# Conv layer: depthwise-tap matmuls, tile finishing and layer-norm statistics moved one channel tile later

A Trainium2 kernel in raw Bass, reviewed for correctness before it was run.

## The reference

~~~python
import math
import jax, jax.numpy as jnp
from jax import lax
import numpy as np
D_MODEL = 1024
BATCH = 1
SEQ = 512
DEPTH = 2
DEC_BATCH = 8
DEC_SEQ = 1
PAST_LEN = 512
PAGE_SIZE = 128
N_MIXERS = 2
N_HEADS = 16
HEAD_DIM = D_MODEL // N_HEADS
D_FF = 2816
CONV_WIDTH = 31
D_PLE = 256
Q_BLOCK = 128
RMS_EPS = 1e-6
LN_EPS = 1e-5
LOGIT_BIAS_INIT = -7.0
N_ATTN_LAYERS = (DEPTH + 1) // 2
N_CONV_LAYERS = DEPTH // 2
kernel_name = "stickbreaking_conformer_macaron_step"
def rmsnorm(x, g):
    xf = x.astype(jnp.float32)
    y = xf * lax.rsqrt(jnp.mean(xf * xf, axis=-1, keepdims=True) + RMS_EPS) * g.astype(jnp.float32)
    return y.astype(x.dtype)
def layernorm(x, g, b):
    xf = x.astype(jnp.float32)
    mu = jnp.mean(xf, axis=-1, keepdims=True)
    var = jnp.mean(jnp.square(xf - mu), axis=-1, keepdims=True)
    y = (xf - mu) * lax.rsqrt(var + LN_EPS) * g.astype(jnp.float32) + b.astype(jnp.float32)
    return y.astype(x.dtype)
def swiglu(h, wg, wu, wd):
    return (jax.nn.silu(h @ wg) * (h @ wu)) @ wd
def qkv_project(h, w_qkv, q_gain, k_gain):
    B, T, _ = h.shape
    qkv = (h @ w_qkv).reshape(B, T, 3, N_HEADS, HEAD_DIM)
    q = rmsnorm(qkv[:, :, 0], q_gain)
    k = rmsnorm(qkv[:, :, 1], k_gain)
    return q, k, qkv[:, :, 2]
def sb_attend(q, k, v, bias, q_pos, k_pos):
    scale = 1.0 / math.sqrt(q.shape[-1])
    z = jnp.einsum('bqhd,bkhd->bhqk', q, k).astype(jnp.float32) * scale \
        + bias.astype(jnp.float32)[None, :, None, None]
    mask = k_pos[None, :] < q_pos[:, None]
    log_not = jnp.where(mask, jax.nn.log_sigmoid(-z), 0.0)
    after = lax.cumsum(log_not, axis=3, reverse=True) - log_not
    a = jnp.where(mask, jnp.exp(jax.nn.log_sigmoid(z) + after), 0.0)
    return jnp.einsum('bhqk,bkhd->bqhd', a.astype(v.dtype), v)
def sb_prompt(q, k, v, bias):
    B, T, H, Dh = q.shape
    nb = T // Q_BLOCK
    qb = q.reshape(B, nb, Q_BLOCK, H, Dh).transpose(1, 0, 2, 3, 4)
    pos = jnp.arange(T, dtype=jnp.int32)
    posb = pos.reshape(nb, Q_BLOCK)
    ob = lax.map(lambda a: sb_attend(a[0], k, v, bias, a[1], pos), (qb, posb))
    return ob.transpose(1, 0, 2, 3, 4).reshape(B, T, H, Dh)
def conv_module(h, buf, w_in, w_dw, b_dw, ln_g, ln_b, w_out):
    u = h @ w_in
    g = u[..., :D_MODEL] * jax.nn.sigmoid(u[..., D_MODEL:])
    xc = jnp.concatenate([buf.astype(g.dtype), g], axis=1)
    y = lax.conv_general_dilated(xc, w_dw[:, None, :].astype(xc.dtype), window_strides=(1,),
                                 padding='VALID', dimension_numbers=('NWC', 'WIO', 'NWC'),
                                 feature_group_count=D_MODEL) + b_dw
    y = jax.nn.silu(layernorm(y, ln_g, ln_b))
    return y @ w_out, xc[:, -(CONV_WIDTH - 1):]
def setup_inputs(seed: int = 0) -> dict:
    key = jax.random.key(seed)
    ks = iter(jax.random.split(key, 48))
    f32 = jnp.float32
    def nrm(shape, scale):
        return jax.random.normal(next(ks), shape, f32) * scale
    def gain(shape):
        return 1.0 + 0.05 * jax.random.normal(next(ks), shape, f32)
    n_pages = PAST_LEN // PAGE_SIZE
    n_used = DEC_BATCH * n_pages
    n_phys = n_used + max(1, n_used // 4)
    page_table = jax.random.permutation(next(ks), n_phys)[:n_used].reshape(DEC_BATCH, n_pages).astype(jnp.int32)
    return {
        "x_prompt": nrm((BATCH, SEQ, D_MODEL), 1.0),
        "x_sample": nrm((DEC_BATCH, DEC_SEQ, D_MODEL), 1.0),
        "cache_k": nrm((N_ATTN_LAYERS, n_phys, PAGE_SIZE, N_HEADS, HEAD_DIM), 1.0),
        "cache_v": nrm((N_ATTN_LAYERS, n_phys, PAGE_SIZE, N_HEADS, HEAD_DIM), 1.0),
        "state_conv": nrm((N_CONV_LAYERS, DEC_BATCH, CONV_WIDTH - 1, D_MODEL), 0.5),
        "page_table": page_table,
        "p_prompt": nrm((DEPTH, BATCH, SEQ, D_PLE), 1.0),
        "p_sample": nrm((DEPTH, DEC_BATCH, DEC_SEQ, D_PLE), 1.0),
        "norm_ffn1": gain((DEPTH, D_MODEL)),
        "ffn1_wg": nrm((DEPTH, D_MODEL, D_FF), D_MODEL ** -0.5),
        "ffn1_wu": nrm((DEPTH, D_MODEL, D_FF), D_MODEL ** -0.5),
        "ffn1_wd": nrm((DEPTH, D_FF, D_MODEL), D_FF ** -0.5),
        "norm_mix": gain((DEPTH, D_MODEL)),
        "attn_w_qkv": nrm((N_ATTN_LAYERS, D_MODEL, 3 * D_MODEL), D_MODEL ** -0.5),
        "attn_q_norm": gain((N_ATTN_LAYERS, HEAD_DIM)),
        "attn_k_norm": gain((N_ATTN_LAYERS, HEAD_DIM)),
        "attn_logit_bias": LOGIT_BIAS_INIT + nrm((N_ATTN_LAYERS, N_HEADS), 0.1),
        "attn_w_o": nrm((N_ATTN_LAYERS, D_MODEL, D_MODEL), D_MODEL ** -0.5),
        "conv_w_in": nrm((N_CONV_LAYERS, D_MODEL, 2 * D_MODEL), D_MODEL ** -0.5),
        "conv_w_dw": nrm((N_CONV_LAYERS, CONV_WIDTH, D_MODEL), CONV_WIDTH ** -0.5),
        "conv_b_dw": nrm((N_CONV_LAYERS, D_MODEL), 0.02),
        "conv_ln_g": gain((N_CONV_LAYERS, D_MODEL)),
        "conv_ln_b": nrm((N_CONV_LAYERS, D_MODEL), 0.02),
        "conv_w_out": nrm((N_CONV_LAYERS, D_MODEL, D_MODEL), D_MODEL ** -0.5),
        "norm_ffn2": gain((DEPTH, D_MODEL)),
        "ffn2_wg": nrm((DEPTH, D_MODEL, D_FF), D_MODEL ** -0.5),
        "ffn2_wu": nrm((DEPTH, D_MODEL, D_FF), D_MODEL ** -0.5),
        "ffn2_wd": nrm((DEPTH, D_FF, D_MODEL), D_FF ** -0.5),
        "norm_ple": gain((DEPTH, D_MODEL)),
        "ple_w_gate": nrm((DEPTH, D_MODEL, D_MODEL), D_MODEL ** -0.5),
        "ple_w_proj": nrm((DEPTH, D_PLE, D_MODEL), D_PLE ** -0.5),
    }
def reference(x_prompt, x_sample, cache_k, cache_v, state_conv, page_table, p_prompt, p_sample,
              norm_ffn1, ffn1_wg, ffn1_wu, ffn1_wd, norm_mix,
              attn_w_qkv, attn_q_norm, attn_k_norm, attn_logit_bias, attn_w_o,
              conv_w_in, conv_w_dw, conv_b_dw, conv_ln_g, conv_ln_b, conv_w_out,
              norm_ffn2, ffn2_wg, ffn2_wu, ffn2_wd, norm_ple, ple_w_gate, ple_w_proj):
    xp, xs = x_prompt, x_sample
    Bp, Tp, _ = xp.shape
    Bs, Ts, _ = xs.shape
    kp_l, vp_l, ks_l, vs_l, cp_l, cs_l = [], [], [], [], [], []
    for i in range(DEPTH):
        xp = xp + 0.5 * swiglu(rmsnorm(xp, norm_ffn1[i]), ffn1_wg[i], ffn1_wu[i], ffn1_wd[i])
        xs = xs + 0.5 * swiglu(rmsnorm(xs, norm_ffn1[i]), ffn1_wg[i], ffn1_wu[i], ffn1_wd[i])
        hp = rmsnorm(xp, norm_mix[i])
        hs = rmsnorm(xs, norm_mix[i])
        j = i // N_MIXERS
        if i % N_MIXERS == 0:
            bias = attn_logit_bias[j]
            qp, kp, vp = qkv_project(hp, attn_w_qkv[j], attn_q_norm[j], attn_k_norm[j])
            op = sb_prompt(qp, kp, vp, bias)
            qs, ks_, vs = qkv_project(hs, attn_w_qkv[j], attn_q_norm[j], attn_k_norm[j])
            past_k = cache_k[j][page_table].reshape(Bs, -1, N_HEADS, HEAD_DIM).astype(ks_.dtype)
            past_v = cache_v[j][page_table].reshape(Bs, -1, N_HEADS, HEAD_DIM).astype(vs.dtype)
            past = past_k.shape[1]
            k_all = jnp.concatenate([past_k, ks_], axis=1)
            v_all = jnp.concatenate([past_v, vs], axis=1)
            q_pos = past + jnp.arange(Ts, dtype=jnp.int32)
            k_pos = jnp.arange(past + Ts, dtype=jnp.int32)
            os_ = sb_attend(qs, k_all, v_all, bias, q_pos, k_pos)
            xp = xp + op.reshape(Bp, Tp, D_MODEL) @ attn_w_o[j]
            xs = xs + os_.reshape(Bs, Ts, D_MODEL) @ attn_w_o[j]
            kp_l.append(kp); vp_l.append(vp); ks_l.append(ks_); vs_l.append(vs)
        else:
            zero_buf = jnp.zeros((Bp, CONV_WIDTH - 1, D_MODEL), hp.dtype)
            mp, bufp = conv_module(hp, zero_buf, conv_w_in[j], conv_w_dw[j], conv_b_dw[j],
                                   conv_ln_g[j], conv_ln_b[j], conv_w_out[j])
            ms, bufs = conv_module(hs, state_conv[j], conv_w_in[j], conv_w_dw[j], conv_b_dw[j],
                                   conv_ln_g[j], conv_ln_b[j], conv_w_out[j])
            xp = xp + mp
            xs = xs + ms
            cp_l.append(bufp); cs_l.append(bufs)
        xp = xp + 0.5 * swiglu(rmsnorm(xp, norm_ffn2[i]), ffn2_wg[i], ffn2_wu[i], ffn2_wd[i])
        xs = xs + 0.5 * swiglu(rmsnorm(xs, norm_ffn2[i]), ffn2_wg[i], ffn2_wu[i], ffn2_wd[i])
        xp = xp + jax.nn.sigmoid(rmsnorm(xp, norm_ple[i]) @ ple_w_gate[i]) * (p_prompt[i].astype(xp.dtype) @ ple_w_proj[i])
        xs = xs + jax.nn.sigmoid(rmsnorm(xs, norm_ple[i]) @ ple_w_gate[i]) * (p_sample[i].astype(xs.dtype) @ ple_w_proj[i])
    new_k_prompt = jnp.stack(kp_l)
    new_v_prompt = jnp.stack(vp_l)
    new_k_sample = jnp.stack(ks_l)
    new_v_sample = jnp.stack(vs_l)
    new_conv_prompt = jnp.stack(cp_l)
    new_conv_sample = jnp.stack(cs_l)
    return (xp, xs, new_k_prompt, new_v_prompt, new_k_sample, new_v_sample, new_conv_prompt, new_conv_sample)
_drawn_inputs = setup_inputs
def setup_inputs(seed=0):
    import zlib
    import numpy as np
    out = dict(_drawn_inputs(seed))
    spreads = {}
    factors = {'attn_q_norm': 64.0,
     'attn_logit_bias': 64.0,
     'conv_b_dw': 3.374,
     'conv_ln_b': 6.621,
     'norm_ple': 4.886,
     'cache_v': 8.0,
     'attn_w_o': 8.0}
    for name, (base, spread) in spreads.items():
        noise = np.random.default_rng([zlib.crc32(name.encode()), seed]).standard_normal(out[name].shape)
        drawn = base * np.exp(spread * noise) if base else spread * noise
        out[name] = __import__('jax').numpy.asarray(drawn.astype(out[name].dtype))
    for name, factor in factors.items():
        out[name] = (out[name] * factor).astype(out[name].dtype)
    return out
~~~

## The kernel before

This version passed the check below.

Parts that the change does not touch are left out, as marked.

~~~python
from contextlib import ExitStack
import concourse.bass as bass
from concourse import mybir
F32 = mybir.dt.float32
F32R = mybir.dt.float32r
BF16 = mybir.dt.bfloat16
I32 = mybir.dt.int32
ACT = mybir.ActivationFunctionType
ALU = mybir.AluOpType
AX = mybir.AxisListType
ds = bass.ds
P = 128
D = 1024
KD = D // P
FF = 2816
KF = FF // P
KH = KF // 2
TP = 512
NT = TP // P
NS = 8
T = TP + NS
HALF = T // 2
NH = 16
HD = 64
NP = KD
PG = 4
UNITS = 5
TAPS = 31
PAD = TAPS - 1
GROUPS = 7
TAPS_PE = 4 * GROUPS
Q = 32
GW = TP + 4 * (GROUPS - 1)
DP = 256
KP = DP // P
EPS = 1e-6
LN_EPS = 1e-5
SLAB = KH * P
LOG_EXP = "natural_log_exp_and_others"
SIGMOIDS = "sigmoid_and_others"
NORMS = ("norm_ffn1", "norm_mix", "norm_ffn2", "norm_ple")
VECS = 11 * KD
def build(nc, io):
    ctx = ExitStack()
    with ctx:
        def sb(name, shape, dt=F32):
            return ctx.enter_context(nc.sbuf_tensor(name, shape, dt))
        def sem(name):
            return ctx.enter_context(nc.semaphore(name))
# ... lines 50 to 80 left out
        def phase_memory(*specs):
            with ExitStack() as stack:
                return [stack.enter_context(nc.sbuf_tensor(n, s, d)) for n, s, d in specs]
# ... lines 84 to 106 left out
        ps = ctx.enter_context(nc.psum_tensor("ps", [P, 4, 2, 512], F32))
# ... lines 108 to 115 left out
        taps_rows = nc.dram_tensor("taps_rows", (P, 4 * KD * GROUPS), F32, kind="Internal").ap()
        diag_rows = nc.dram_tensor("diag_rows", (KD, P, 4 * GROUPS * Q), F32, kind="Internal").ap()
        g_rows = nc.dram_tensor("g_rows", (2, P, PAD + TP), F32, kind="Internal").ap()
        y_sum, d_sum, dev = sumsq, log_ms, s_prod
        q_rows = nc.dram_tensor("q_rows", (NS, D), F32, kind="Internal").ap()
# ... lines 121 to 418 left out
        L = at["load", 0]
# ... lines 420 to 473 left out
        def load_pe(pe):
# ... lines 475 to 486 left out
            R = TAPS * KD // 2
# ... lines 488 to 557 left out
        M = at["mix", 0]
# ... lines 559 to 598 left out
        UNIT = (((0, 3, 0),), ((1, 3, 0),), ((0, 2, 0), (0, 0, 3 * P)), ((1, 2, 0), (1, 0, 3 * P)),
                ((0, 1, 0), (1, 1, 2 * P)))
        TURNED = UNITS + 1
        OS = TURNED + UNITS
        OUT = OS + 1
        USES = OUT + 1
# ... lines 605 to 1269 left out
                    if on_gpsimd(b, g):
                        pool.wait_ge(k_cache_in[g], 16 * b + 16)
                        pool.tensor_tensor(kc[:, g, :], kc[:, g, :], q_bc, ALU.mult).then_inc(kp_ok, 1)
        C = at["mix", 1]
        state_in = sem("state_in")
        state_mm = sem("state_mm")
        state_ok = sem("state_ok")
        g_ok = sem("g_ok")
        g4_in = [sem("g4_in0"), sem("g4_in1")]
        diag4_ok = sem("diag4_ok")
        diag_rows_in = sem("diag_rows_in")
        diag4_in = [sem(f"diag4_in{k}") for k in range(KD)]
        taps_mm = sem("taps_mm")
        own_ok = sem("own_ok")
        y_ok = sem("y_ok")
        sum_ok = sem("sum_ok")
        st_prod = sem("st_prod")
        ys_ok = sem("ys_ok")
        ln_mm = sem("ln_mm")
        yc_ok = sem("yc_ok")
        ysq_ok = sem("ysq_ok")
        var_ok = sem("var_ok")
        yn_ok = sem("yn_ok")
        c_fn = sem("c_fn")
        c_hi_ok = sem("c_hi_ok")
        c_lo_ok = sem("c_lo_ok")
        tail_mm = sem("tail_mm")
        tail_ok = sem("tail_ok")
        conv_out = sem("conv_out")
        early_mm = sem("early_mm")
        mean_ok = sem("mean_ok")
        def conv_sp(sp):
            n0 = C["slab"]
            def both(k):
                for c in range(2):
                    src = io["conv_w_in"][0].rearrange("(k p) f -> p k f", p=P)[:, :, ds(c * D + k * P, P)]
                    load_slab(sp, n0 + 2 * k + c, c, src, KD)
            def shifted(k):
                sp.wait_ge(g_ok, 2 * k + 1)
                if k >= 2:
                    sp.wait_ge(taps_mm, k - 1)
                sp.dma_start(g_rows[k % 2], g_pad[:, k % 2, :]).then_inc(g_rows_in, 16)
                sp.wait_ge(g_rows_in, 16 * k + 16)
                for j in range(4):
                    sp.dma_start(g4[j * Q:(j + 1) * Q, k % 2, :, :],
                                 g_rows[k % 2].rearrange("(g c) t -> c g t", g=4)[:, :, j:j + GW]).then_inc(g4_in[k % 2], 16)
            def diag_back(k):
                sp.dma_start(diag4[:, k, :, :, :].rearrange("p g i c -> p (g i c)"), diag_rows[k]).then_inc(diag4_in[k], 16)
            both(0)
            both(1)
            sp.wait_ge(slab_used, n0)
            sp.wait_ge(diag_rows_in, 16 * KD)
            diag_back(0)
            diag_back(1)
            sp.dma_start(st_rows[:, :, :], io["state_conv"][0].rearrange("(a b) w f -> a (b w) f", a=2).rearrange(
                "a r f -> r a f")).then_inc(state_in, 16)
            both(2)
            shifted(0)
            sp.wait_ge(state_in, 16)
            for b in range(NS // 2):
                rows = st_rows[b * PAD + 1:(b + 1) * PAD, :, :]
                out = io["new_conv_sample"][0].rearrange("(a b) w f -> b w a f", a=2)
                both(b + 3)
                diag_back(b + 2)
                sp.dma_start(out[b, 0:PAD - 1, :, :], rows).then_inc(conv_out, 16)
                shifted(b + 1)
            both(KD - 1)
            for k in range(KD - 3, KD):
                if k < KD - 1:
                    diag_back(k + 1)
                shifted(k)
        def conv_tail_sp(sp):
            sp.wait_ge(tail_ok, 1)
            sp.dma_start(io["new_conv_prompt"][0, 0], cv_tok[0:PAD, :]).then_inc(conv_out, 16)
            sp.dma_start(io["new_conv_sample"][0, :, PAD - 1, :], cv_tok[PAD:, :]).then_inc(conv_out, 16)
        def conv_pe(pe):
            n0, t0 = C["slab"], C["tile"]
            def tile(k, c, wait_h=False):
                pe.wait_ge(slab_lo, n0 + 2 * k + c + 1)
                pe.wait_ge(evac, t0 + 2 * k + c - 1)
                wait_k = (lambda k: pe.wait_ge(h_lo_ok, C["xt"] - KD + k + 1)) if wait_h else None
                products(pe, slot(c), c, 0, range(KD), h_hi, h_lo, 0, True, True, wait_k).then_inc(slab_used, 1)
            def taps_pe(k):
                pe.wait_ge(g4_in[k % 2], 64 * (k // 2 + 1))
                pe.wait_ge(diag4_in[k], 16)
                if k < 2:
                    pe.wait_ge(state_ok, 3)
                else:
                    pe.wait_ge(y_ok, k - 1)
                for i in range(GROUPS):
                    for g in range(4):
                        ins = pe.matmul(ps[g * Q:(g + 1) * Q, 3, k % 2, :], diag4[:, k, g, i, :],
                                        g4[:, k % 2, g, 4 * i:4 * i + TP], start=i == 0, stop=i == GROUPS - 1)
                ins.then_inc(taps_mm, 1)
            def across(s, src, first=True, last=True):
                for b in range(2):
                    ins = pe.matmul(slot(s)[:, b, :], ones[:, :], src[:, b * HALF:(b + 1) * HALF], start=first, stop=last)
                if last:
                    ins.then_inc(ln_mm, 1)
            tile(0, 0, True)
            pe.wait_ge(evac, t0)
            stat_pe(pe, C)
            tile(0, 1)
            tile(1, 0)
            pe.wait_ge(state_in, 16)
            R = 4 * PAD
            for s in range(2):
                if s:
                    pe.wait_ge(rms_ok, C["norm"] + 1)
                for k in range(s * 4, s * 4 + 4):
                    for a in range(2):
                        ins = pe.transpose(ps[:, 2 + s, k // 2 % 2, (k % 2) * 2 * R + a * R:(k % 2) * 2 * R + (a + 1) * R],
                                           st_rows[:, a, k * P:(k + 1) * P], ident[0:R, 0:R])
                ins.then_inc(state_mm, 1)
            tile(1, 1)
            taps_pe(0)
            for k in range(2, KD):
                tile(k, 0)
                tile(k, 1)
                if k == 5:
                    pe.wait_ge(y_sum_ok, 4)
                    across(2, y_sum)
                taps_pe(k - 1)
            pe.wait_ge(g_ok, 2 * KD)
            pe.wait_ge(evac, t0 + 2 * KD)
            for k in range(KD):
                ins = pe.transpose(ps[0:PAD + NS, 0, k // 4, k % 4 * P:(k % 4 + 1) * P], g_last[:, k, :], ident[:, :])
            ins.then_inc(tail_mm, 1)
            pe.wait_ge(mean_4_ok, 1)
            pe.wait_ge(y_sum_ok, KD - 1)
            across(2, y_sum, True, False)
            taps_pe(KD - 1)
            pe.wait_ge(d_sum_ok, KD - 1)
            across(1, d_sum, True, False)
            pe.wait_ge(y_ok, KD)
            across(2, y[:, KD - 1, :], False, True)
            pe.wait_ge(ysq_ok, KD)
            across(1, square[:, (KD - 1) % 2, :], False, True)
        CO = at["mixout", 1]
        def conv_out_sp(sp):
            w = io["conv_w_out"][0]
            for s in range(4):
                sp.wait_ge(slab_lo, CO["slab"] + s - 1)
                sp.dma_start(w_raw[:, s % 2, 0:D].rearrange("p (k c) -> p k c", k=2),
                             w.rearrange("(k p) f -> p k f", p=P)[:, 2 * s:2 * s + 2, 0:4 * P]).then_inc(slab_in[s % 2], 16)
            for m in range(4, KD):
                load_slab(sp, CO["slab"] + m, m % 2, slab_src(w, m), KD)
        def conv_out_pe(pe):
            n0, t0 = CO["slab"], CO["tile"]
            pe.wait_ge(tail_ok, 1)
            def add(s, kk, m):
                return products(pe, slot(m), s % 2, (kk * 4 + m) * P, range(1), c_hi, c_lo, 2 * s + kk,
                                s == 0 and kk == 0, s == 3 and kk == 1)
            for s in range(3):
                pe.wait_ge(slab_lo, n0 + s + 1)
                for kk in range(2):
                    pe.wait_ge(c_lo_ok, 2 * s + kk + 1)
                    for m in range(4):
                        ins = add(s, kk, m)
                ins.then_inc(slab_used, 1)
            pe.wait_ge(slab_lo, n0 + 4)
            pe.wait_ge(c_lo_ok, KD)
            for m in range(4):
                for kk in range(2):
                    ins = add(3, kk, m)
                ins.then_inc(early_mm if m < 3 else slab_used, 1)
            for m in range(4, KD):
                pe.wait_ge(slab_lo, n0 + m + 1)
                pe.wait_ge(evac, t0 + (m - 3 if m < 6 else m - 1))
                products(pe, slot(m % 2), m % 2, 0, range(KD), c_hi, c_lo, 0, True, True).then_inc(slab_used, 1)
        def conv_out_act(act):
            n0 = CO["slab"]
            def post(m):
                x_post_act(act, CO, 1, 2, m, m % 2)
            for m in range(2, 5):
                split_hi(act, n0 + m, (n0 + m) // 2, m % 2)
            post(0)
            post(1)
            split_hi(act, n0 + 5, (n0 + 5) // 2, 1)
            post(2)
            post(3)
            for m in range(6, KD):
                split_hi(act, n0 + m, (n0 + m) // 2, m % 2)
                post(m - 2)
        def conv_out_dve(dve):
            n0 = CO["slab"]
            def add(m):
                if m < 3:
                    dve.wait_ge(early_mm, m + 1)
                else:
                    dve.wait_ge(slab_used, n0 + m + 1)
                s = m if m < 4 else m % 2
                xm = halves(x[:, m, :])
                dve.tensor_tensor(xm, slot(s), xm, ALU.add).then_inc(evac, 1)
            for m in range(2, 5):
                split_lo(dve, n0 + m, m % 2)
            add(0)
            add(1)
            x_post_dve(dve, CO, 1, 2, 0)
            add(2)
            x_post_dve(dve, CO, 1, 2, 1)
            add(3)
            split_lo(dve, n0 + 5, 1)
            x_post_dve(dve, CO, 1, 2, 2)
            x_post_dve(dve, CO, 1, 2, 3)
            for m in range(6, KD):
                split_lo(dve, n0 + m, m % 2)
                add(m - 2)
                x_post_dve(dve, CO, 1, 2, m - 2)
        DEVS = {k: {5: (0, 1), 6: (2, 3, 4), 7: (5, 6)}.get(k, ()) for k in range(KD)}
        def conv_act(act, prev):
            n0 = C["slab"]
            for j in range(2):
                split_hi(act, n0 + j, n0 // 2, j)
                prev(j)
            def sigmoid(k):
                act.wait_ge(evac, C["tile"] + 2 * k + 2)
                act.activation(s_act[:, :], s_gate[:, :], ACT.Sigmoid).then_inc(act_fn, 1)
            for j in range(2):
                split_hi(act, n0 + 2 + j, n0 // 2 + 1, j)
                if j == 0:
                    stat_act(act, C)
            def squared(k):
                act.wait_ge(dev_ok, k + 1)
                if k >= 2:
                    act.wait_ge(d_sum_ok, k - 1)
                act.activation(square[:, k % 2, :], dev[:, :], ACT.Square).then_inc(ysq_ok, 1)
            sigmoid(0)
            for k in range(1, KD):
                if k < KD - 1:
                    for j in range(2):
                        split_hi(act, n0 + 2 * k + 2 + j, n0 // 2 + k + 1, j)
                sigmoid(k)
                for d in DEVS[k]:
                    squared(d)
            for j in range(2):
                split_hi(act, CO["slab"] + j, CO["slab"] // 2, j)
            act.wait_ge(tail_mm, 1)
            act.activation(cv_tok[:, :], ps[0:PAD + NS, 0, :, :].rearrange("p b t -> p (b t)"), ACT.Copy).then_inc(tail_ok, 1)
            act.preload_act_table_set(LOG_EXP)
            squared(KD - 1)
            act.wait_ge(off_ok, 1)
            act.activation(s_act[:, :], dev[:, :], ACT.Square).then_inc(off_ok, 1)
            act.wait_ge(off_ok, 3)
            act.activation(s_gate[:, :], s_gate[:, :], ACT.Ln, bias=eps[:, 1:2]).then_inc(var_ok, 1)
            act.wait_ge(var_ok, 1)
            act.activation(s_up[:, :], s_gate[:, :], ACT.Exp, scale=-0.5).then_inc(var_ok, 1)
            for k in range(KD):
                act.wait_ge(yn_ok, k + 1)
                act.activation(y[:, k, :], y[:, k, :], ACT.Silu, scale=gains[:, 9 * KD + k:9 * KD + k + 1],
                               bias=gains[:, 10 * KD + k:10 * KD + k + 1]).then_inc(c_fn, 1)
                act.wait_ge(c_fn, k + 1)
                act.activation(c_hi[:, k, :], y[:, k, :], ACT.Copy).then_inc(c_hi_ok, 1)
        def conv_dve(dve, prev_evac, prev_lo):
            n0, t0 = C["slab"], C["tile"]
            for j in range(2):
                prev_evac(j)
                split_lo(dve, n0 + j, j)
                prev_lo(j)
            dve.memset(g_pad[:, :, 0:PAD], 0.0).then_inc(state_ok, 1)
            dve.wait_ge(rms_ok, C["norm"] + 1)
            def state():
                for s in range(2):
                    dve.wait_ge(state_mm, s + 1)
                    for b in range(2):
                        ins = dve.tensor_copy(st[:, s * 4 + b * 2:s * 4 + b * 2 + 2, :, :],
                                              ps[:, 2 + s, b, 0:2 * NS * PAD].rearrange("p (k b w) -> p k b w", k=2, b=NS))
                    ins.then_inc(state_ok, 1)
            def state_sum():
                dve.wait_ge(state_ok, 3)
                dve.tensor_tensor(st[:, :, :, :], st[:, :, :, :],
                                  taps[:, 0:PAD * KD].rearrange("p (w k) -> p k w", k=KD).unsqueeze(2).broadcast_to(
                                      [P, KD, NS, PAD]), ALU.mult).then_inc(st_prod, 1)
                dve.wait_ge(st_prod, 1)
                dve.tensor_reduce(y[:, :, TP:T], st[:, :, :, :], AX.X, ALU.add).then_inc(ys_ok, 1)
                dve.wait_ge(ys_ok, 1)
                dve.tensor_tensor(y[:, :, TP:T], y[:, :, TP:T], gains[:, 8 * KD:9 * KD].unsqueeze(2).broadcast_to(
                    [P, KD, NS]), ALU.add).then_inc(ys_ok, 1)
            def tap(w, k):
                return taps[:, w * KD + k:w * KD + k + 1]
            def gated(k):
                dve.wait_ge(act_fn, C["fn"] + k + 1)
                if k >= 2:
                    dve.wait_ge(g_rows_in, 16 * (k - 1))
                dve.tensor_tensor(g_pad[:, k % 2, PAD:PAD + TP], s_up[:, 0:TP], s_act[:, 0:TP], ALU.mult).then_inc(g_ok, 1)
                dve.tensor_tensor(g_last[:, k, :], s_up[:, TP - PAD:T], s_act[:, TP - PAD:T], ALU.mult).then_inc(g_ok, 1)
            def deviation(k):
                dve.wait_ge(mean_4_ok, 1)
                dve.wait_ge(y_ok, k + 1)
                if k:
                    dve.wait_ge(ysq_ok, k)
                dve.tensor_tensor(dev[:, :], y[:, k, :], mean_4[:, :], ALU.subtract).then_inc(dev_ok, 1)
            def own_taps(k):
                o0 = (TAPS - TAPS_PE) * k
                for i, w in enumerate(range(TAPS_PE, TAPS)):
                    acc = (own_a, own_b)[i % 2][:, k % 2, :]
                    src = g_pad[:, k % 2, w:w + TP]
                    if i < 2:
                        dve.wait_ge(g_ok, 2 * k + 1)
                        ins = dve.tensor_scalar(acc, src, tap(w, k), gains[:, 8 * KD + k:8 * KD + k + 1] if i == 0 else None,
                                                ALU.mult, *((ALU.add,) if i == 0 else ()))
                    else:
                        dve.wait_ge(own_ok, o0 + i - 1)
                        ins = dve.scalar_tensor_tensor(acc, src, tap(w, k), acc, ALU.mult, ALU.add)
                    ins.then_inc(own_ok, 1)
            def finish(k):
                o1 = (TAPS - TAPS_PE) * (k + 1)
                dve.wait_ge(taps_mm, k + 1)
                dve.wait_ge(own_ok, o1 - 1)
                dve.tensor_tensor(own_b[:, k % 2, :], own_b[:, k % 2, :], ps[:, 3, k % 2, :], ALU.add).then_inc(sum_ok, 1)
                dve.wait_ge(g_ok, 2 * k + 2)
                dve.wait_ge(ys_ok, 2)
                dve.scalar_tensor_tensor(y[:, k, TP:T], g_last[:, k, PAD:], tap(PAD, k), y[:, k, TP:T], ALU.mult, ALU.add)
                dve.wait_ge(sum_ok, k + 1)
                dve.wait_ge(own_ok, o1)
                dve.tensor_tensor(y[:, k, 0:TP], own_a[:, k % 2, :], own_b[:, k % 2, :], ALU.add).then_inc(y_ok, 1)
            scaled(dve, s_up[:, :], 0, n0)
            split_lo(dve, n0 + 2, 0)
            scaled(dve, s_gate[:, :], 1, n0 + 1)
            split_lo(dve, n0 + 3, 1)
            gated(0)
            state()
            for k in range(1, KD):
                dve.wait_ge(g_ok, 2 * k)
                scaled(dve, s_up[:, :], 0, n0 + 2 * k)
                if k < KD - 1:
                    split_lo(dve, n0 + 2 * k + 2, 0)
                own_taps(k - 1)
                scaled(dve, s_gate[:, :], 1, n0 + 2 * k + 1)
                if k < KD - 1:
                    split_lo(dve, n0 + 2 * k + 3, 1)
                gated(k)
                if k == 1:
                    state_sum()
                finish(k - 1)
                if k == 5:
                    dve.wait_ge(ln_mm, 1)
                    dve.tensor_scalar(halves(mean_4[:, :]), slot(2), 2.0 / D, None, ALU.mult).then_inc(mean_4_ok, 1)
                for d in DEVS[k]:
                    deviation(d)
            own_taps(KD - 1)
            for j in range(2):
                split_lo(dve, CO["slab"] + j, j)
            finish(KD - 1)
            deviation(KD - 1)
            dve.wait_ge(ln_mm, 2)
            dve.wait_ge(ysq_ok, KD)
            dve.scalar_tensor_tensor(halves(dev[:, :]), slot(2), 1.0 / D, halves(mean_4[:, :]),
                                     ALU.mult, ALU.subtract).then_inc(off_ok, 1)
            def centred(k):
                dve.wait_ge(dev_ok, k + 1)
                if k < KD - 1:
                    dve.wait_ge(y_sum_ok, k + 1)
                if k < 5:
                    yk = halves(y[:, k, :])
                    dve.scalar_tensor_tensor(yk, slot(2), 1.0 / D, yk, ALU.mult, ALU.subtract).then_inc(yc_ok, 1)
                else:
                    dve.wait_ge(mean_ok, 1)
                    dve.tensor_tensor(y[:, k, :], dev[:, :], y[:, k, :], ALU.subtract).then_inc(yc_ok, 1)
            for k in range(3):
                centred(k)
            dve.wait_ge(ln_mm, 3)
            dve.wait_ge(off_ok, 2)
            dve.scalar_tensor_tensor(halves(s_gate[:, :]), slot(1), 1.0 / D, halves(s_act[:, :]),
                                     ALU.mult, ALU.subtract).then_inc(off_ok, 1)
            dve.tensor_scalar(halves(dev[:, :]), slot(2), 1.0 / D, None, ALU.mult).then_inc(mean_ok, 1)
            centred(3)
            centred(4)
            dve.wait_ge(var_ok, 2)
            for k in range(KD):
                dve.wait_ge(yc_ok, k + 1)
                dve.scalar_tensor_tensor(y[:, k, :], y[:, k, :], -1.0, s_up[:, :], ALU.mult, ALU.mult).then_inc(yn_ok, 1)
                if 0 < k < 4:
                    centred(k + 4)
                if k:
                    conv_lo(dve, k - 1)
            conv_lo(dve, KD - 1)
        def conv_lo(dve, k):
            dve.wait_ge(c_hi_ok, k + 1)
            dve.tensor_tensor(c_lo[:, k, :], y[:, k, :], c_hi[:, k, :].bitcast(F32), ALU.subtract).then_inc(c_lo_ok, 1)
        def conv_pool(pool):
            pass
        def diags_pool(pool):
            n0 = at["up1", 1]["slab"]
            pool.wait_ge(slab_used, n0)
            pool.wait_ge(taps_rows_in, 16)
            for j in range(4):
                pool.dma_start(tap4[j * Q:(j + 1) * Q, :, :, :].rearrange("p g k i -> p g (k i)"),
                               taps_rows.rearrange("(g c) (j r) -> j c g r", g=4, j=4)[j]).then_inc(tap4_in, 16)
            pool.tensor_tensor(ident4[:, :], ident[:, 0:Q], ident[:, Q:2 * Q], ALU.add).then_inc(ident4_ok, 1)
            for g in (2, 3):
                pool.wait_ge(ident4_ok, g - 1)
                pool.tensor_tensor(ident4[:, :], ident4[:, :], ident[:, g * Q:(g + 1) * Q], ALU.add).then_inc(ident4_ok, 1)
            pool.wait_ge(ident4_ok, 3)
            pool.wait_ge(tap4_in, 64)
            for k in range(KD):
                pool.wait_ge(slab_used, n0 + 4 * k + 4)
                if k:
                    pool.wait_ge(diag_rows_in, 16 * k)
                pool.tensor_tensor(diag_made[:, :, :, :], ident4[:, :].unsqueeze(1).unsqueeze(1).broadcast_to([P, 4, GROUPS, Q]),
                                   tap4[:, :, k, :].unsqueeze(3).broadcast_to([P, 4, GROUPS, Q]), ALU.mult).then_inc(diag4_ok, 1)
                pool.wait_ge(diag4_ok, k + 1)
                pool.dma_start(diag_rows[k], diag_made[:, :, :, :].rearrange("p g i c -> p (g i c)")).then_inc(diag_rows_in, 16)
        def conv_sums_pool(pool):
            def add_y(k):
                pool.wait_ge(y_ok, k + 1)
                if k == 0:
                    pool.wait_ge(stat_mm, C["norm"] + 1)
                    pool.tensor_copy(y_sum[:, :], y[:, 0, :]).then_inc(y_sum_ok, 1)
                else:
                    pool.wait_ge(y_sum_ok, k)
                    if k == 4:
                        pool.wait_ge(ln_mm, 1)
                    pool.tensor_tensor(y_sum[:, :], y_sum[:, :], y[:, k, :], ALU.add).then_inc(y_sum_ok, 1)
            def add_d(k):
                pool.wait_ge(ysq_ok, k + 1)
                if k == 0:
                    pool.wait_ge(rms_ok, C["norm"] + 1)
                    pool.tensor_copy(d_sum[:, :], square[:, 0, :]).then_inc(d_sum_ok, 1)
                else:
                    pool.wait_ge(d_sum_ok, k)
                    pool.tensor_tensor(d_sum[:, :], d_sum[:, :], square[:, k % 2, :], ALU.add).then_inc(d_sum_ok, 1)
            for k in range(5):
                add_y(k)
            for k in range(5, KD):
                for d in DEVS[k]:
                    add_d(d)
                if k < KD - 1:
                    add_y(k)
        y_mm = sem("y_mm")
        y_tok = sem("y_tok")
        y_out = [sem("y_out0"), sem("y_out1")]
        def ple_sp(sp, a, layer):
            n0 = a["slab"]
            for g in range(2):
                src = io["ple_w_proj"][layer].rearrange("(k p) f -> p k f", p=P)[:, :, g * 4 * P:(g + 1) * 4 * P]
                sp.wait_ge(slab_lo, n0 + g - 1)
                sp.dma_start(w_raw[:, g, 0:KP * 4 * P].rearrange("p (k c) -> p k c", k=KP), src).then_inc(slab_in[g], 16)
            with sp.Fori(0, KD // 2) as half:
                for j in range(2):
                    load_slab(sp, n0 + 2 + 2 * half + j, j, slab_src(io["ple_w_gate"][layer], 2 * half + j), KD)
            if layer == 0:
                load_p(sp, 1)
            else:
                for m in range(KD):
                    sp.wait_ge(y_tok, 2 * m + 2)
                    sp.dma_start(io["y_prompt"][0].rearrange("(n p) f -> p n f", p=P)[:, :, m * P:(m + 1) * P],
                                 out_tok[:, m % 2, :, :]).then_inc(y_out[m % 2], 16)
                sp.dma_start(io["y_sample"].rearrange("b a f -> (b a) f"), outs_tok[:, :]).then_inc(y_out[0], 16)
        def ple_pe(pe, a, layer):
            n0, t0 = a["slab"], a["tile"]
            pe.wait_ge(p_in, 32 * (layer + 1))
            for k in range(KP):
                for n in range(NT):
                    pe.transpose(ps[:, 2 + k, 0, n * P:(n + 1) * P], p_tok[:, n, k * P:(k + 1) * P], ident[:, :])
                pe.transpose(ps[:, 2 + k, 1, 0:NS], ps_tok[:, k * P:(k + 1) * P], ident[0:NS, 0:NS]).then_inc(p_t, 1)
            for m in range(KD):
                g, q = divmod(m, 4)
                if q == 0:
                    pe.wait_ge(slab_lo, n0 + g + 1)
                if m == 0:
                    pe.wait_ge(p_lo_ok, 2 * KP * (layer + 1))
                pe.wait_ge(evac, t0 + m - 1)
                for k in range(KP):
                    w = slice((k * 4 + q) * P, (k * 4 + q + 1) * P)
                    for n, (wt, mv) in enumerate(((w_hi, p_hi), (w_hi, p_lo), (w_lo, p_hi))):
                        for b in range(2):
                            ins = pe.matmul(ps[:, m % 2, b, 0:HALF], wt[:, g, w], mv[:, k, b * HALF:(b + 1) * HALF],
                                            start=k == 0 and n == 0, stop=k == KP - 1 and n == 2)
                ins.then_inc(slab_used if q == 3 else pp_mm, 1)
            def gate(m, s, wait_h=False):
                pe.wait_ge(slab_lo, n0 + 3 + m)
                pe.wait_ge(evac, t0 + KD + m - 1)
                wait_k = (lambda k: pe.wait_ge(h_lo_ok, at["down2", layer]["xt"] + k + 1)) if wait_h else None
                products(pe, slot(s), s, 0, range(KD), h_hi, h_lo, 0, True, True, wait_k).then_inc(slab_used, 1)
            def turned(m):
                pe.wait_ge(x_new, KD + m + 1)
                pe.wait_ge(y_tok, 2 * m - 2) if m > 1 else None
                for n in range(NT):
                    pe.transpose(ps[:, 2 + m % 2, 0, n * P:(n + 1) * P], x[:, m, n * P:(n + 1) * P], ident[:, :])
                pe.transpose(ps[0:NS, 2 + m % 2, 1, 0:P], x[:, m, TP:T], ident[:, :]).then_inc(y_mm, 1)
            gate(0, 0, True)
            stat_pe(pe, dict(a, xt=at["down2", layer]["xt"] + KD))
            gate(1, 1)
            if layer == 0:
                with pe.Fori(1, KD // 2) as half:
                    gate(2 * half, 0)
                    gate(2 * half + 1, 1)
            else:
                pe.wait_ge(rms_ok, a["norm"] + 1)
                for m in range(2, KD):
                    gate(m, m % 2)
                    if m >= 4:
                        turned(m - 4)
                for m in range(4, KD):
                    turned(m)
        def ple_act(act, a, layer, prev):
            n0 = a["slab"]
            split_hi(act, n0, n0 // 2, 0)
            for k in range(KP):
                act.wait_ge(p_t, KP * layer + k + 1)
                act.activation(p_hi[:, k, 0:TP], ps[:, 2 + k, 0, :], ACT.Copy).then_inc(p_hi_ok, 1)
                act.activation(p_hi[:, k, TP:T], ps[:, 2 + k, 1, 0:NS], ACT.Copy).then_inc(p_hi_ok, 1)
            prev(0)
            split_hi(act, n0 + 1, n0 // 2, 1)
            prev(1)
            split_hi(act, n0 + 2, n0 // 2 + 1, 0)
            split_hi(act, n0 + 3, n0 // 2 + 1, 1)
            stat_act(act, a)
            def sigmoid(m):
                act.wait_ge(evac, a["tile"] + KD + m + 1)
                act.activation(s_act[:, :], s_gate[:, :], ACT.Sigmoid).then_inc(act_fn, 1)
            def finish(m):
                if layer == 0:
                    act.wait_ge(x_new, m + 1)
                    act.wait_ge(acc_ok, a["xt"] + m - 1)
                    act.activation(square[:, m % 2, :], x[:, m, :],
                                   ACT.Square).then_inc(sq_ok, 1)
                else:
                    act.wait_ge(y_mm, m + 1)
                    if m >= 2:
                        act.wait_ge(y_out[m % 2], 16 * (m // 2))
                    act.activation(out_tok[:, m % 2, :, :].rearrange("p n f -> p (n f)"), ps[:, 2 + m % 2, 0, :],
                                   ACT.Copy).then_inc(y_tok, 1)
                    act.activation(outs_tok[:, m * P:(m + 1) * P], ps[0:NS, 2 + m % 2, 1, 0:P], ACT.Copy).then_inc(y_tok, 1)
            def next_h(m):
                act.activation(h_hi[:, m, :], x[:, m, :], ACT.Copy, scale=gain_col(1, 0, m)).then_inc(h_hi_ok, 1)
            for m in range(KD):
                if m < KD - 2 or layer == 0 and m < KD - 1:
                    split_hi(act, n0 + 4 + m, n0 // 2 + 2 + m // 2, m % 2)
                if layer == 0 and m == KD - 1:
                    act.wait_ge(slab_used, n0 + 2 + KD)
                    next_h(0)
                    next_h(1)
                sigmoid(m)
                if layer == 0:
                    finish(m)
                elif m >= 4:
                    finish(m - 4)
            if layer == 0:
                for m in range(2, KD):
                    next_h(m)
                split_hi(act, n0 + 3 + KD, (n0 + 3 + KD) // 2, 1)
            if layer == 1:
                for m in range(4, KD):
                    finish(m)
        def ple_dve(dve, a, layer, prev_evac, prev_lo):
            n0, t0 = a["slab"], a["tile"]
# ... lines 1818 to 1854 left out
        LAYERS = range(2)
# ... lines 1856 to 1950 left out
_INS = ("x_prompt", "x_sample", "cache_k", "cache_v", "state_conv", "page_table", "p_prompt", "p_sample",
# ... lines 1952 to 1954 left out
_OUTS = (("y_prompt", (1, 512, 1024)), ("y_sample", (8, 1, 1024)),
# ... lines 1956 to 1958 left out
def kernel(**inputs):
# ... lines 1960 to 1965 left out
    for name in _INS:
        a = _np.ascontiguousarray(inputs[name])
        arrays[f"in_{name}"] = a
        io[name] = nc.dram_tensor(f"in_{name}", a.shape, _mybir.dt.from_np(a.dtype), kind="ExternalInput").ap()
    for name, shape in _OUTS:
        io[name] = nc.dram_tensor(f"out_{name}", shape, _mybir.dt.float32, kind="ExternalOutput").ap()
# ... lines 1972 to 1975 left out
~~~

## The change

The change runs the depthwise-tap matmuls of a channel tile one tile later on the tensor engine, between the two projection tiles of a later step, so that the shifted-copy DMAs have more time to land before `taps_pe` needs them. The vector engine's `finish` moves back by one step to match, and the early mean over four tiles moves from step 5 to step 6. `DEVS`, the squares on the scalar engine and the running sums on GpSimd are re-dealt over the last two steps, with tile 6 handled after the loop. At the tail, `taps_pe(KD - 1)` is issued before the closing statistics matmuls.

~~~diff
--- before.py
+++ after.py
@@ -1381,25 +1381,25 @@
                         ins = pe.transpose(ps[:, 2 + s, k // 2 % 2, (k % 2) * 2 * R + a * R:(k % 2) * 2 * R + (a + 1) * R],
                                            st_rows[:, a, k * P:(k + 1) * P], ident[0:R, 0:R])
                 ins.then_inc(state_mm, 1)
             tile(1, 1)
-            taps_pe(0)
             for k in range(2, KD):
                 tile(k, 0)
-                tile(k, 1)
-                if k == 5:
+                if k == 6:
                     pe.wait_ge(y_sum_ok, 4)
                     across(2, y_sum)
-                taps_pe(k - 1)
+                taps_pe(k - 2)
+                tile(k, 1)
+            taps_pe(KD - 2)
             pe.wait_ge(g_ok, 2 * KD)
             pe.wait_ge(evac, t0 + 2 * KD)
             for k in range(KD):
                 ins = pe.transpose(ps[0:PAD + NS, 0, k // 4, k % 4 * P:(k % 4 + 1) * P], g_last[:, k, :], ident[:, :])
             ins.then_inc(tail_mm, 1)
+            taps_pe(KD - 1)
             pe.wait_ge(mean_4_ok, 1)
             pe.wait_ge(y_sum_ok, KD - 1)
             across(2, y_sum, True, False)
-            taps_pe(KD - 1)
             pe.wait_ge(d_sum_ok, KD - 1)
             across(1, d_sum, True, False)
             pe.wait_ge(y_ok, KD)
             across(2, y[:, KD - 1, :], False, True)
@@ -1475,9 +1475,9 @@
             for m in range(6, KD):
                 split_lo(dve, n0 + m, m % 2)
                 add(m - 2)
                 x_post_dve(dve, CO, 1, 2, m - 2)
-        DEVS = {k: {5: (0, 1), 6: (2, 3, 4), 7: (5, 6)}.get(k, ()) for k in range(KD)}
+        DEVS = {k: {6: (0, 1, 2), 7: (3, 4, 5)}.get(k, ()) for k in range(KD)}
         def conv_act(act, prev):
             n0 = C["slab"]
             for j in range(2):
                 split_hi(act, n0 + j, n0 // 2, j)
@@ -1501,8 +1501,9 @@
                         split_hi(act, n0 + 2 * k + 2 + j, n0 // 2 + k + 1, j)
                 sigmoid(k)
                 for d in DEVS[k]:
                     squared(d)
+            squared(KD - 2)
             for j in range(2):
                 split_hi(act, CO["slab"] + j, CO["slab"] // 2, j)
             act.wait_ge(tail_mm, 1)
             act.activation(cv_tok[:, :], ps[0:PAD + NS, 0, :, :].rearrange("p b t -> p (b t)"), ACT.Copy).then_inc(tail_ok, 1)
@@ -1600,15 +1601,18 @@
                     split_lo(dve, n0 + 2 * k + 3, 1)
                 gated(k)
                 if k == 1:
                     state_sum()
-                finish(k - 1)
-                if k == 5:
+                else:
+                    finish(k - 2)
+                if k == 6:
                     dve.wait_ge(ln_mm, 1)
                     dve.tensor_scalar(halves(mean_4[:, :]), slot(2), 2.0 / D, None, ALU.mult).then_inc(mean_4_ok, 1)
                 for d in DEVS[k]:
                     deviation(d)
             own_taps(KD - 1)
+            finish(KD - 2)
+            deviation(KD - 2)
             for j in range(2):
                 split_lo(dve, CO["slab"] + j, j)
             finish(KD - 1)
             deviation(KD - 1)
@@ -1690,13 +1694,14 @@
                     pool.wait_ge(d_sum_ok, k)
                     pool.tensor_tensor(d_sum[:, :], d_sum[:, :], square[:, k % 2, :], ALU.add).then_inc(d_sum_ok, 1)
             for k in range(5):
                 add_y(k)
-            for k in range(5, KD):
+            for k in range(6, KD):
                 for d in DEVS[k]:
                     add_d(d)
-                if k < KD - 1:
-                    add_y(k)
+                add_y(k - 1)
+            add_y(KD - 2)
+            add_d(KD - 2)
         y_mm = sem("y_mm")
         y_tok = sem("y_tok")
         y_out = [sem("y_out0"), sem("y_out1")]
         def ple_sp(sp, a, layer):
~~~

## The check

The check is the build for the chip, then a run in the instruction-level simulator with its race detector on. The run must end, and the outputs must be finite and agree with the reference within bounds. The ways it can end:

A. it passes
B. a data race: two accesses to the same memory (SBUF, PSUM or DRAM) that nothing orders, a PSUM bank conflict among them
C. a semaphore race: a wait that different increments can meet, or an increment or clear that is not ordered with a wait and can change what the wait sees
D. deadlock or hang: instructions wait on each other for ever, whether the build finds the cycle, the simulator stops, or the run times out
E. NaN or inf turns up in an output or on the way
F. wrong values: finite, but they differ from the reference by more than the check allows
G. a read of memory that was never written or still holds another tile's data, or an access out of bounds
H. the build refuses the kernel: no space, an operand or instruction that the hardware rules do not allow, or a check of the builder such as low-precision accumulation
I. the chip stops the program with an error

## The review, before the run

`KD` is 8. Each engine was traced in the new order.

**PE and SP, deadlock.** PE now runs `tile(k,0)`, `taps_pe(k-2)`, `tile(k,1)`.
- - `taps_pe(k-2)` needs `shifted(k-2)`, which SP issues before `both(k+1)`.
- `shifted(k)` waits for `taps_mm >= k-1`, which `taps_pe(k-2)` gives. `both(k+2)`, just before it, already depends on `tile(k,1)`.
- `taps_pe(k)` waits for `y_ok >= k-1`, which is `finish(k-2)` in DVE step k. PE asks for it in step k+2. No cycle found.

**PSUM.** `taps_pe(k)` writes bank `(3, k%2)` after `y_ok >= k-1`, so `finish(k-2)` has drained it. `taps_pe(0)` and `taps_pe(1)` wait for `state_ok >= 3`. `across(2, ...)` reuses slot 2 after `mean_4_ok`. The tail transposes use slot 0 after `evac` reaches `t0 + 16`. Safe.

**Early mean.** At k = 6 PE waits for `y_sum_ok >= 4`. `add_y(4)` is held by `ln_mm >= 1`, so exactly four tiles are summed. Safe.

**Deviations and squares.** DVE and ACT handle 0,1,2, then 3,4,5, then 6, then 7. `dev` is guarded by `ysq_ok`, and `square[k%2]` by `d_sum_ok >= k-1`. Pool issues `add_d(0..6)` once each, so `d_sum_ok` ends at 7 as PE expects. Safe.

**`g_pad` reuse.** `finish(k-2)` now follows `gated(k)`. `own_taps(k-1)` waits for `own_ok >= 3(k-1)+1` before that, so the older readers of `g_pad[k%2]` are done. Safe.

**`own_a`/`own_b` reuse.** `own_taps(k)` now follows `finish(k-2)` by half a step, and in steps 2 to 5 no semaphore covers its last read. It is a same-engine write after read. The kernel waits in similar spots: `dve.wait_ge(g_ok, 2 * k)` before `s_up` is rewritten, and `dev_ok` in `centred`. This is a second suspect.

**`conv_sums_pool`, the least trustworthy place.**
- The first loop issues `add_y(0)` to `add_y(4)`.
- `for k in range(6, KD)` has k = 6 and 7, and `add_y(k - 1)` issues `add_y(5)` and `add_y(6)`.
- The new line `add_y(KD - 2)` is then `add_y(6)` again.

The old loop issued tiles 0 to 6 once each. The new one makes eight adds, and `y_sum_ok` ends at 8.

The second `add_y(6)` waits for `y_ok >= 7` and `y_sum_ok >= 6`. Both already hold when the first `add_y(6)` starts. The repeat therefore reads and rewrites `y_sum` in place with no wait on the first add. Every other link of this chain waits for its predecessor with `pool.wait_ge(y_sum_ok, k)`.

PE also waits for only `y_sum_ok >= KD - 1`, which is 7, before `across(2, y_sum, True, False)`. The first `add_y(6)` meets that wait. PE may then stream `y_sum` while Pool writes the repeat into it. No semaphore orders this read and write.

The repeat does not hang anything, because all waits are `>=` and none needs an exact 7. Without a detector, the mean would count tile 6 twice whenever the repeat lands before PE reads. That would move the layer norm by a finite amount. With the detector on, the unordered accesses to `y_sum` should be reported first.

A semaphore race is less likely. The increments come from one engine in order, and back-to-back increments such as the two on `g_ok` were already accepted.

**Shapes, dtypes, space.** No allocation, access pattern or operand kind changes, so a build refusal is unlikely.

Chances: A 3%, B 84%, C 3%, D 2%, E 1%, F 5%, G 1%, H 1%, I 0%.

Forecast: B

## The result

The version failed with a data race.

~~~text
RaceCondition: Single-core race (core 0)
WRITE(own_a) without proper synchronization with prior op READ(own_a) which is DVE instruction #944, but this WRITE is only synchronized with DVE instructions through #942.
Prior Instruction I-5582 : DVE TensorTensor wait:S[own_ok]>=3 out=[dt.float32@y_set:[[4160, 128], [1, 512]]] in=[dt.float32@own_a_set:[[1024, 128], [1, 512]], dt.float32@own_b_set:[[1024, 128], [1, 512]]] op=AluOpType.add  update:S[y_ok]++1
Current Instruction I-5589 : DVE TensorScalarPtr wait:S[g_ok]>=5 out=[dt.float32@own_a_set:[[1024, 128], [1, 512]]] in=[dt.float32@g_pad_set+28:[[1084, 128], [1, 512]], dt.float32@taps_set+226:[[248, 128], [1, 1]], dt.float32@gains_set+66:[[88, 128], [1, 1]]] op0=AluOpType.mult reverse0=False op1=AluOpType.add reverse1=False apply_transpose=False is_tensor_scalar_addr=False is_scalar_tensor_tensor=False is_tensor_tensor_scan=False negate_second_output=False  update:S[own_ok]++1
~~~

## The repair

A later version passed the same check. Against the failing version:

~~~diff
--- before.py
+++ after.py
@@ -1561,18 +1561,20 @@
                     dve.wait_ge(ysq_ok, k)
                 dve.tensor_tensor(dev[:, :], y[:, k, :], mean_4[:, :], ALU.subtract).then_inc(dev_ok, 1)
             def own_taps(k):
                 o0 = (TAPS - TAPS_PE) * k
                 for i, w in enumerate(range(TAPS_PE, TAPS)):
                     acc = (own_a, own_b)[i % 2][:, k % 2, :]
                     src = g_pad[:, k % 2, w:w + TP]
                     if i < 2:
                         dve.wait_ge(g_ok, 2 * k + 1)
+                        if k >= 2:
+                            dve.wait_ge(y_ok, k - 1)
                         ins = dve.tensor_scalar(acc, src, tap(w, k), gains[:, 8 * KD + k:8 * KD + k + 1] if i == 0 else None,
                                                 ALU.mult, *((ALU.add,) if i == 0 else ()))
                     else:
                         dve.wait_ge(own_ok, o0 + i - 1)
                         ins = dve.scalar_tensor_tensor(acc, src, tap(w, k), acc, ALU.mult, ALU.add)
                     ins.then_inc(own_ok, 1)
             def finish(k):
                 o1 = (TAPS - TAPS_PE) * (k + 1)
                 dve.wait_ge(taps_mm, k + 1)
@@ -1690,21 +1692,22 @@
                 if k == 0:
                     pool.wait_ge(rms_ok, C["norm"] + 1)
                     pool.tensor_copy(d_sum[:, :], square[:, 0, :]).then_inc(d_sum_ok, 1)
                 else:
                     pool.wait_ge(d_sum_ok, k)
                     pool.tensor_tensor(d_sum[:, :], d_sum[:, :], square[:, k % 2, :], ALU.add).then_inc(d_sum_ok, 1)
             for k in range(5):
                 add_y(k)
             for k in range(6, KD):
+                if k == KD - 1:
+                    add_y(5)
                 for d in DEVS[k]:
                     add_d(d)
-                add_y(k - 1)
             add_y(KD - 2)
             add_d(KD - 2)
         y_mm = sem("y_mm")
         y_tok = sem("y_tok")
         y_out = [sem("y_out0"), sem("y_out1")]
         def ple_sp(sp, a, layer):
             n0 = a["slab"]
             for g in range(2):
                 src = io["ple_w_proj"][layer].rearrange("(k p) f -> p k f", p=P)[:, :, g * 4 * P:(g + 1) * 4 * P]
~~~

## Which parts matter

Each of these was run through the same check:

- only the part of the repair at lines 1570 to 1570 (from `ins = dve.tensor_scalar(acc, src, tap(w, k), gains[:, 8 * KD + k:8 * K`) of the failing version: failed with a data race ("RaceCondition: Single-core race (core 0) / READ(sumsq) without proper synchronization with prior op WRITE(sumsq) which is Pool instruction #113, but this READ is only synchronized with Pool instructions through #111. / Prior Instruction I-1822 :  PL TensorTensor wait:S[y_sum_ok]>=6 out=[dt.float32@sumsq_set:[[520, 128], [1, 520]]] in=[dt.float32@sumsq_set:[[520, 128], [1, 520]], dt.float32@y_set+3120:[[4160, 128], [1, 520]]] op=AluOpType.add  update:S[y_sum_ok]++1")
- only the part of the repair at lines 1699 to 1701 (from `for d in DEVS[k]:`) of the failing version: failed with a data race, as before

## Why

The change holds two independent faults, and both are data races. The run reported the one that comes earlier in the kernel.

**Fault 1: `own_a` on the vector engine.** The message gives the trips.
- The prior read waits for `own_ok` >= 3. In `finish(k)` that is `o1 = (TAPS - TAPS_PE) * (k + 1)` with k = 0, so it is the last add of `finish(0)`.
- The write waits for `g_ok` >= 5, which is `2 * k + 1` with k = 2. Its gains offset 66 is `8 * KD + 2`. So it is the first product of `own_taps(2)`.
- Both use `own_a[:, 0, :]`, because `k % 2` is 0.

Before the change, `finish(0)` ran in step 1. `own_taps(1)` came after it in step 2 and waited for `own_ok` >= 4, an increment issued later than the read. Step 3's `dve.wait_ge(g_ok, 2 * k)` likewise rested on `gated(2)`, also issued after `finish(0)`.

After the change, step 2 runs `own_taps(1)`, `gated(2)`, then `finish(0)`. The increments behind those two waits are now issued ahead of the read, and the `sum_ok` wait in `finish(1)`, which used to run in step 2, now comes after `own_taps(2)`.

The message's numbers fit. `finish(0)` issues the `own_b` add (#942), the sample-column update (#943) and the final add (#944). `dve.wait_ge(sum_ok, k + 1)` covers #942. By the printed lines, no wait on the vector engine between #944 and `own_taps(2)` rests on the `y_ok` increment of #944.

By the printed lines, `own_taps(3)` to `own_taps(5)` have the same gap. For `own_taps(6)` and `own_taps(7)`, the `mean_4_ok` and `y_ok` waits in `deviation` close it. Only the first site was reported.

**Fault 2: `y_sum` on GpSimd.** In `for k in range(6, KD)`, `add_y(k - 1)` issues tiles 5 and 6. The new `add_y(KD - 2)` then issues tile 6 again. The repeat's wait, `y_sum_ok` >= 6, was already met before the first `add_y(6)`.

The run with only the wait repaired failed here. Its prior write reads `y_set+3120`, and 3120 is 6 × 520, which is tile 6. `y_sum` is `sumsq`. The current instruction is not printed, but the count fits the repeat as the reader. The order is `add_d(4)` (#111), `add_d(5)` (#112), first `add_y(6)` (#113). `add_d(5)` waits for `d_sum_ok` >= 5, which syncs through #111. PE's wait for 7 would have covered #113.

**The repair.** `dve.wait_ge(y_ok, k - 1)` for k >= 2 waits for the increment that `finish(k - 2)` attaches to the reading add. That orders the actual reader before the writer and is a cure. It sits under `i < 2`, so it precedes the writes of both `own_a` and `own_b`.

The GpSimd part keeps the same order of adds and drops the repeated `add_y(6)`. That also removes a double count.

Each part alone failed with a data race, and both together passed, so both are needed.

**Not settled.** No run shows what values the double add would have produced. No run separates the `i = 0` wait from the `i = 1` wait.

## On a chip

The repeated `add_y(6)` can do harm by the code: tile 6 enters the layer-norm sum twice if it lands before PE reads `y_sum`, and PE's wait for `y_sum_ok` >= 7 does not hold back the repeat's write. For `own_a` nothing shown decides it: the Trainium skill's VectorE page measures stale same-engine reads after writes and says one intervening DVE op removes them, but it does not measure a write after a read, and here other DVE instructions lie between.

## The review in hindsight

The letter was right, and both faults were named. The reported one was filed as "a second suspect", in the sentence "in steps 2 to 5 no semaphore covers its last read", which is the exact gap.

The flaw is in the ranking: "the unordered accesses to `y_sum` should be reported first". That ignored time. `own_taps(2)` runs in step 3, while the repeated `add_y(6)` runs after the Pool loop, so `own_a` had to be met first. The review noted that the kernel waits in similar spots, which spoke for the suspicion, but it did not name what had covered this one. The old order answers that: `own_taps(1)`, with its `own_ok` >= 4 wait, used to follow `finish(0)`.

The `y_sum` analysis held. The run with only the wait repaired failed on that buffer. Of the two conflicts the review gave there, the instruction count fits the repeat's own read of `y_sum` rather than PE's.

## What to carry to other kernels

When a compute consumer is moved later in a software pipeline, check each double buffer it reads: the next writer needs a wait on an increment that shows that read has completed, such as one attached to the reading instruction, or, on the reader's own engine, an explicit drain, and waits that covered it by accident may now rest on earlier instructions. Same-engine program order did not satisfy this race detector for a write after a read. When a loop's range and index both shift, list the calls it now makes: here tile 6 was added twice, and `>=` waits let the extra call through. After one race is fixed, expect the next one behind it, since the report stopped at the first.
